# A change to a kernel

A Trainium2 kernel in raw Bass. Each change is traced through the code before it is run; then its result is given, and at the end why.

## The inputs

From the reference program:

~~~python
D_MODEL = 1024
BATCH = 1
SEQ = 512
DEPTH = 2
N_META = 16
CHUNK = 128
EPS = 1e-6
SSD_HEADS = 16
SSD_HEAD_DIM = 64
SSD_INNER = SSD_HEADS * SSD_HEAD_DIM
SSD_GROUPS = 4
SSD_STATE = 128
SSD_CONV = 4
SSD_XBC = SSD_INNER + 2 * SSD_GROUPS * SSD_STATE
RET_HEADS = 4
RET_QK_DIM = 256
RET_V_DIM = 256
RET_QK_WIDTH = RET_HEADS * RET_QK_DIM
RET_WIDTH = RET_HEADS * RET_V_DIM
SB_HEADS = 16
SB_HEAD_DIM = 64
SB_WIDTH = SB_HEADS * SB_HEAD_DIM
LRU_WIDTH = 1024
LRU_BLOCKS = 8
LRU_BLOCK = LRU_WIDTH // LRU_BLOCKS
LRU_CONV = 4
LRU_C = 8.0
FFN_DIM = 2816
FFN_CONV = 3
MIX0_IN = SSD_INNER + SSD_XBC + SSD_HEADS + 2 * RET_QK_WIDTH + 2 * RET_WIDTH
MIX0_OUT = SSD_INNER + RET_WIDTH
MIX1_IN = 3 * SB_WIDTH + 2 * LRU_WIDTH
MIX1_OUT = SB_WIDTH + LRU_WIDTH
kernel_name = 'hybrid_ssd_retention_stickbreak_rglru_block'
~~~

The reference program's inputs, by name, type and shape:

~~~text
x: float32 [1, 512, 1024]
meta_tokens: float32 [16, 1024]
l0_mix_norm: float32 [1024]
l0_w_in: float32 [1024, 7184]
l0_ssd_conv_w: float32 [4, 2048]
l0_ssd_conv_b: float32 [2048]
l0_ssd_dt_bias: float32 [16]
l0_ssd_a_log: float32 [16]
l0_ssd_d: float32 [16]
l0_ssd_norm: float32 [1024]
l0_ret_norm: float32 [1024]
l0_w_out: float32 [2048, 1024]
l0_ffn_norm: float32 [1024]
l0_ffn_w_in: float32 [1024, 5632]
l0_ffn_conv_w: float32 [3, 5632]
l0_ffn_conv_b: float32 [5632]
l0_ffn_w_out: float32 [2816, 1024]
l1_mix_norm: float32 [1024]
l1_w_in: float32 [1024, 5120]
l1_lru_conv_w: float32 [4, 1024]
l1_lru_conv_b: float32 [1024]
l1_lru_wa: float32 [8, 128, 128]
l1_lru_ba: float32 [1024]
l1_lru_wx: float32 [8, 128, 128]
l1_lru_bx: float32 [1024]
l1_lru_lambda: float32 [1024]
l1_w_out: float32 [2048, 1024]
l1_ffn_norm: float32 [1024]
l1_ffn_w_in: float32 [1024, 5632]
l1_ffn_conv_w: float32 [3, 5632]
l1_ffn_conv_b: float32 [5632]
l1_ffn_w_out: float32 [2816, 1024]
final_norm: float32 [1024]
~~~

## The kernel

This version passes the check below. Parts that the changes do not touch are left out, as marked.

~~~python
import concourse.bass as bass
from concourse import mybir
from contextlib import ExitStack
P = 128
D_MODEL, SEQ, N_META = 1024, 512, 16
T = SEQ + N_META
H2 = T // 2
FROM_MIX1, FROM_CONV1, FROM_OUT = 12, 14, N_META
KD = D_MODEL // P
EPS = 1e-6
SSD_HEADS, SSD_GROUPS, HEAD = 16, 4, 64
HPG = SSD_HEADS // SSD_GROUPS
RET_HEADS = 4
# ... lines 14 to 55 left out
NORMS = ("mix0", "ffn0", "mix1", "ffn1", "final")
W_DT, W_SSD, W_RET, W_OUT0, W_FI0, W_FO0 = 0, 1, 25, 57, 73, 117
W_L1, W_OUT1, W_FI1, W_FO1, W_END = 133, 173, 189, 233, 249
T_DT, T_SSD, T_RET, T_OUT0, T_FI0, T_FO0 = 0, 1, 25, 57, 73, 117
# ... lines 60 to 69 left out
class At:
    def __init__(self, a, i, c):
        self.a, self.i, self.c = a, i, c
        self.v = a * i + c
        self.par = c % 2
        self.half = (a // 2) * i + c // 2
def wait_count(eng, sem, n):
    if isinstance(n, int) and n <= 0:
        return
    eng.wait_ge(sem, n)
class Chain:
    def __init__(self, eng, sem):
        self.eng, self.sem, self.base, self.n = eng, sem, 0, 0
    def link(self, ins):
        ins.then_inc(self.sem, 1)
        self.n += 1
        self.eng.wait_ge(self.sem, self.base + self.n)
    def enter(self, i, lo, per):
        self.saved, self.per = self.base + self.n, per
        self.base, self.n = self.saved + per * (i - lo), 0
    def leave(self, lo, hi):
        assert self.n == self.per, f"{self.n} links in the loop's body, not {self.per}"
        self.base, self.n = self.saved + self.per * (hi - lo), 0
def build(nc, x_h, vec_h, cst_h, dec_h, w_dt, w_ssd, w_ret, w_out0, w_fi0, w_fo0, w_l1, w_out1, w_fi1, w_fo1,
# ... lines 94 to 97 left out
    with ctx:
        def sb(name, shape, dt=f32, where=ctx):
            return where.enter_context(nc.sbuf_tensor(name, shape, dt))
        def sem(name):
            return ctx.enter_context(nc.semaphore(name))
# ... lines 103 to 109 left out
        cst = sb("cst", [P, 5 * P])
# ... lines 111 to 113 left out
        neg_r = sb("neg_r", [P, 2, P], f32r)
        ident, ones = cst[:, 0:P], cst[:, P:2 * P]
        sq = sb("sq", [P, 2, T])
        acc = sb("acc", [P, T])
        rstd = sb("rstd", [P, T])
# ... lines 119 to 123 left out
        def scope():
            return ExitStack()
        with scope() as mix:
# ... lines 127 to 131 left out
            with scope() as s1:
# ... lines 133 to 146 left out
            with scope() as s2:
                rq = sb("rq", [P, 2, T], f32, s2)
                rk = sb("rk", [P, 2, T], f32, s2)
                rt = sb("rt", [P, T], f32, s2)
                v_tok = sb("v_tok", [P, NT, 256], f32, s2)
                sdec = sb("sdec", [P, CAUSAL], f32, s2)
                osq = sb("osq", [P, 2, T], f32, s2)
                rope = sb("rope", [P, 2, T], f32, s2)
# ... lines 155 to 160 stand in the diff
                q_turned, k_turned = (sb(n, [P, T], f32, s3) for n in ("q_turned", "k_turned"))
                vs, gt, xc, tr = vr[:, 0, :], vr[:, 1, :], gr[:, 0, :], gr[:, 1, :]
                ubx = ub[:, 0, 0:3 + T]
                gw = [sb(f"gw{s}", [P, 2 * P], f32, s3) for s in range(2)]
# ... lines 165 to 170 left out
                spare = slice(KD * P, KH * P)
# ... lines 172 to 176 left out
            with scope() as s4:
                y_hi = sb("y_hi", [P, KD, T], f32r, s4)
                y_lo = sb("y_lo", [P, KD, T], f32r, s4)
        with scope() as ffn:
            hid_hi = sb("hid_hi", [P, KF, T], f32r, ffn)
            hid_lo = sb("hid_lo", [P, KF, T], f32r, ffn)
            ubf = [sb(f"ubf{s}", [P, 2 + T], f32, ffn) for s in range(2)]
# ... lines 184 to 189 stand in the diff
            return ap.rearrange("p (h t) -> p h t", h=2)
        def flat(banks):
            return banks.rearrange("p b c -> p (b c)")
# ... lines 193 to 202 left out
        raw_in = [sem(f"raw_in{s}") for s in range(2)]
        hi_done, lo_done, unit_done = sem("hi_done"), sem("lo_done"), sem("unit_done")
        hn_free = sem("hn_free")
        pair_free = [sem(f"pair_free{s}") for s in range(2)]
# ... lines 207 to 212 stand in the diff
        cg_done, cu_done, sg_done = sem("cg_done"), sem("cu_done"), sem("sg_done")
        hidf_done, hhi_done, hlo_done = sem("hidf_done"), sem("hhi_done"), sem("hlo_done")
        final_done, out_done = sem("final_done"), sem("out_done")
        half_done, fadd_done, fsq_done, facc_done = (sem(n) for n in ("half_done", "fadd_done", "fsq_done", "facc_done"))
        fgain_done, fsum_done, froot_done, finv_done, fbc_done = (
            sem(n) for n in ("fgain_done", "fsum_done", "froot_done", "finv_done", "fbc_done"))
        dtx0_done, dtl_done, aexp_done, cs_done, cs_out = (sem(n) for n in ("dtx0_done", "dtl_done", "aexp_done", "cs_done", "cs_out"))
        dtx_done, dtT_done, dtok_done, bc_in = sem("dtx_done"), sem("dtT_done"), sem("dtok_done"), sem("bc_in")
        conv_done, silu_done, txs_done, xdt_done = (
            sem(n) for n in ("conv_done", "silu_done", "txs_done", "xdt_done"))
        cb_done, cbs_done = sem("cb_done"), sem("cbs_done")
        arg_done, e_done, cbm_done, m_done, y_done, yz_done = (
            sem(n) for n in ("arg_done", "e_done", "cbm_done", "m_done", "y_done", "yz_done"))
        ysq_done, ysum_done, ysums_done, yln_done, yrs_done, yout_done = (
            sem(n) for n in ("ysq_done", "ysum_done", "ysums_done", "yln_done", "yrs_done", "yout_done"))
        tab_in, rot_done, tv_done, vtok_done, sc_done, sdec_done = (
            sem(n) for n in ("tab_in", "rot_done", "tv_done", "vtok_done", "sc_done", "sdec_done"))
        o_done, osq_done, osum_done, osums_done, oln_done, ors_done, yg_done, yret_done, gs_done = (
            sem(n) for n in ("o_done", "osq_done", "osum_done", "osums_done", "oln_done", "ors_done", "yg_done",
                             "yret_done", "gs_done"))
        gw_in = [sem(f"gw_in{s}") for s in range(2)]
        xc_done, gates_done, tri_done, la_done, lb_done, root1_done = (
            sem(n) for n in ("xc_done", "gates_done", "tri_done", "la_done", "lb_done", "root1_done"))
        z_done, l_done, spf_done, suf_done, wb_done, w_done, pv_done = (
            sem(n) for n in ("z_done", "l_done", "spf_done", "suf_done", "wb_done", "w_done", "pv_done"))
        lm_done, tvs_done, svmain_done, svtok_done, ysb_done, gu_done, gth_done, ylru_done = (
            sem(n) for n in ("lm_done", "tvs_done", "svmain_done", "svtok_done", "ysb_done", "gu_done", "gth_done", "ylru_done"))
        sum_done, sphi_done, later_done, lathi_done, latlo_done = (
            sem(n) for n in ("sum_done", "sphi_done", "later_done", "lathi_done", "latlo_done"))
        turned_in = sem("turned_in")
        prep_done, spl_done, spl_ln, zero_done = sem("prep_done"), sem("spl_done"), sem("spl_ln"), sem("zero_done")
# ... lines 244 to 249 left out
        def _(sp):
# ... lines 251 to 253 left out
            for c, tiles in enumerate(H_TILES):
# ... lines 255 to 263 left out
            for c in range(8):
                unit(At(8, 0, W_RET + c), w_ret[c])
            with sp.Fori(1, RET_HEADS) as r:
                for c in range(8):
                    unit(At(8, r, W_RET + c), w_ret[8 * r + c])
# ... lines 269 to 272 left out
            stream(W_OUT0, 16, w_out0)
            stream(W_FI0, 2 * KF, w_fi0)
            stream(W_FO0, 16, w_fo0, KH)
            def turn_heads(i, b):
                if isinstance(i, int) and i == 0:
                    sp.wait_ge(zero_done, 1)
                for c, src, dst in ((0, qs[b % 2], q_turned), (1, ks[b % 2], k_turned)):
                    if isinstance(i, int):
                        t = At(10, i, T_L1 + 5 * b + c)
                        sp.wait_ge(pair_free[t.par], t.half + 1)
# ... lines 283 to 318 left out
        def _(pe):
            def gemm(w, t, rhs_hi, rhs_lo, k0=0, kt=KD, first=True, last=True, ready=None, after=None, t0=0,
                     freed=None, psum=None, width=P):
                psum = gp[t.par] if psum is None else psum
                pe.wait_ge(lo_done, w.v + 1)
                if first:
                    wait_count(pe, pair_free[t.par], t.half)
                for k in range(kt):
                    if ready is not None:
                        pe.wait_ge(ready[0], ready[1] + k0 + k + 1)
                    cols = slice(k * P, k * P + width)
                    for n, (wp, rp) in enumerate(((whi, rhs_hi), (whi, rhs_lo), (wlo, rhs_hi))):
# ... lines 331 to 336 left out
                    elif freed is not None:
                        ins.then_inc(freed, 1)
                    if after is not None:
                        after(k)
            def hgemm(w, t, ready=None, after=None, t0=0, freed=None):
                gemm(w, t, hn_hi, hn_lo, ready=ready, after=after, t0=t0, freed=freed)
            def sum_squares(n):
                pe.wait_ge(acc_done, KD * (n + 1))
# ... lines 345 to 352 stand in the diff
                        ins = pe.transpose(sp_[0:SZ[i], bank0 + i // 2, (i % 2) * 256 + c * P:(i % 2) * 256 + (c + 1) * P],
                                           src[:, c, P * i:P * i + SZ[i]], ident)
                ins.then_inc(done, 1)
            def causal(keys, queries, done, pieces):
                for j, q0, n, b, c0, _ in pieces:
                    for d, (kk, qq) in enumerate(zip(keys, queries)):
                        ins = pe.matmul(sp_[0:SZ[j], b, c0:c0 + n], kk[:, P * j:P * j + SZ[j]], qq[:, q0:q0 + n],
                                        start=d == 0, stop=d == len(keys) - 1)
                ins.then_inc(done, 1)
# ... lines 362 to 366 left out
            gemm(At(0, 0, W_DT), At(0, 0, T_DT), hn_hi, hn_lo, ready=(nlo_done, 0), psum=sp_[0:SSD_HEADS, 2:4, :],
                 width=SSD_HEADS)
            def norm_first(k):
                if k == 2:
                    pe.wait_ge(const_in, 16)
                    sum_squares(0)
            for c in range(6):
                hgemm(At(6, 0, W_SSD + c), At(6, 0, T_SSD + c), after=norm_first if c == 1 else None)
                if c == 3:
                    pe.wait_ge(cs_done, 1)
                    for n, src in enumerate((dtx, csr)):
# ... lines 378 to 382 left out
            def ssd_small(g, step):
                if step == 0:
# ... lines 385 to 387 left out
                if step == 1:
                    pe.wait_ge(xdt_done, g + 1)
                    causal([xcv[:, 2, :]], [xcv[:, 3, :]], cb_done, PIECES)
                if step in (3, 4):
                    ssd_values(g, step - 3)
            def ssd_values(g, c):
                pe.wait_ge(m_done, HPG * g + 2 * c + 2)
                for j in range(NT):
                    for q0, n, b in SSD_OUT[c]:
# ... lines 397 to 399 left out
                        for e in range(2):
                            rows = slice(HEAD * e, HEAD * (e + 1))
# ... lines 402 to 405 left out
            def ssd_sums(g):
                pe.wait_ge(ysum_done, g + 1)
                for h in range(2):
                    ins = pe.matmul(sp_[:, 3 * (1 - h), 0:H2], ones, acc[:, h * H2:(h + 1) * H2], start=True, stop=True)
# ... lines 410 to 412 left out
            def ssd_stage(g):
                for c in range(6):
                    later = c == 0 and not (isinstance(g, int) and g < 2)
                    hgemm(At(6, g, W_SSD + c), At(6, g, T_SSD + c), after=ssd_back(g - 2) if later else None)
# ... lines 417 to 429 left out
            def ret_small(r, step):
                if step == 0:
                    wait_count(pe, yret_done, r)
                    pe.wait_ge(pair_free[(T_RET + 5) % 2], (T_RET + 5) // 2 + 1 + 4 * r)
                    to_tokens(vr, 0, tv_done)
                if step == 2:
                    pe.wait_ge(vtok_done, r + 1)
                    pe.wait_ge(rot_done, 2 * (r + 1))
                    causal([rk[:, 0, :], rk[:, 1, :]], [rq[:, 0, :], rq[:, 1, :]], sc_done, RET_PIECES)
                if step == 4:
# ... lines 440 to 451 stand in the diff
                if c < 5:
# ... lines 453 to 465 stand in the diff
                    for kh in range(per):
                        gemm(At(2 * per, i, wb + per * s + kh), At(2, i, tb + s), rhs_hi, rhs_lo, k0=kh * kt, kt=kt,
                             first=kh == 0, last=kh == per - 1, ready=ready if first_pair and s == 0 else None,
# ... lines 469 to 476 left out
            def ffn_in(wb, tb, n, t0=0):
                for s in range(2):
                    hgemm(At(2, 0, wb + s), At(2, 0, tb + s), ready=(nlo_done, KD * n) if s == 0 else None,
                          after=norm_behind(n) if s == 0 else None, t0=t0)
                with pe.Fori(1, KF) as i:
                    for s in range(2):
                        hgemm(At(2, i, wb + s), At(2, i, tb + s), t0=t0)
            project(W_OUT0 + KD, T_OUT0 + KD, y_hi, y_lo, KD, (ylo_done, KD), per=1)
# ... lines 485 to 503 left out
            def suffix(n, e):
# ... lines 505 to 507 left out
                for k, (bk, c0, w, at) in enumerate(OWN_BANKS):
                    pe.wait_ge(sphi_done, 3 * head + k + 1)
                    pe.matmul(sp_[:, bk, c0:c0 + w], neg_r[:, 0, :], sp_hi[:, at:at + w], start=False, stop=True,
                              skip_group_check=True)
                pe.wait_ge(spf_done, head + 1)
                for bk, c0, w, at in OWN_BANKS:
                    pe.matmul(sp_[:, bk, c0:c0 + w], neg_r[:, 0, :], sp_lo[:, at:at + w], start=False, stop=True,
                              skip_group_check=True)
                pe.wait_ge(lathi_done, 3 * head + 3)
                for bk, c0, w, _, part in LATER_BANKS:
                    pe.matmul(sp_[:, bk, c0:c0 + w], neg_r[:, 1, :], later_hi[part][:, 0:w], start=False, stop=True,
                              skip_group_check=True)
                pe.wait_ge(latlo_done, 3 * head + 3)
                for bk, c0, w, _, part in LATER_BANKS:
                    ins = pe.matmul(sp_[:, bk, c0:c0 + w], neg_r[:, 1, :], later_lo[part][:, 0:w], start=False,
                                    stop=True, skip_group_check=True)
                ins.then_inc(suf_done, 1)
            def head_rows(e):
                return slice(HEAD * e, HEAD * (e + 1))
# ... lines 527 to 578 left out
            def l1_block(i, b, freed=None):
                for c in range(5):
                    def after(k):
                        l1_small(i, b, c, k)
                    hgemm(At(10, i, W_L1 + 5 * (b + 1) + c), At(10, i, T_L1 + 5 * (b + 1) + c), after=after,
                          t0=l1_from(c), freed=freed if c == 4 else None)
            for c in range(5):
                hgemm(At(10, 0, W_L1 + c), At(10, 0, T_L1 + c), ready=(nlo_done, 2 * KD) if c == 0 else None,
                      after=norm_behind(2) if c == 0 else None, t0=l1_from(c))
# ... lines 588 to 592 left out
            l1_block(3, 0, freed=hn_free)
            for c in range(KD):
                def after(k):
                    if 0 < c < 6:
                        l1_small(3, 1, c - 1, k)
                    if c == 6 and k == 3:
                        suffix(7, 1)
                    if c == 7 and k == 0:
                        values_first(7, 1)
                        values(7, 1)
                hgemm(At(0, 0, W_OUT1 + c), At(0, 0, T_OUT1 + c), ready=(ylo_done, 2 * KD) if c == 0 else None,
                      after=after, t0=FROM_MIX1)
            project(W_OUT1 + KD, T_OUT1 + KD, y_hi, y_lo, KD, (ylo_done, 3 * KD), per=1, t0=FROM_MIX1)
            ffn_in(W_FI1, T_FI1, 3, t0=FROM_MIX1)
            project(W_FO1, T_FO1, hid_hi, hid_lo, KH, (hlo_done, KF), t0=FROM_OUT, whole=False)
            def last_sums(h, src, start, stop):
                for i in range(2):
                    at = LAST_HALVES[h].start + P * i
                    ins = pe.matmul(sp_[:, 2 * h, i:i + 1], src[:, at:at + P], ones[:, 0:1], start=start and i == 0,
# ... lines 612 to 619 left out
            def last_tile(h, after):
                t = At(0, 0, T_FO1 + KD - 1)
                wait_count(pe, pair_free[t.par], t.half)
                for k in range(KF):
# ... lines 624 to 626 left out
                    cols = slice(k % KH * P, (k % KH + 1) * P)
                    for n, (wp, rp) in enumerate(((whi, hid_hi), (whi, hid_lo), (wlo, hid_hi))):
# ... lines 629 to 632 left out
                    after(k)
            def behind_first_half(k):
                if k == 5:
                    pe.wait_ge(facc_done, 1)
                    last_sums(0, acc, True, True).then_inc(fsum_done, 1)
                if k == 9:
                    last_spread(0)
                if k == KF - 2:
                    pe.wait_ge(acc_done, 5 * KD - 1)
                    last_sums(1, acc, True, False)
# ... lines 643 to 648 left out
        def _(act):
            ch = Chain(act, a_seq)
            def split_hi(w, kt=KD):
                act.wait_ge(raw_in[w.par], 16 * (w.half + 1))
                wait_count(act, unit_done, w.v - 1)
                act.activation(whi[w.par][:, 0:kt * P], raw[w.par][:, 0:kt * P], ACT.Copy).then_inc(hi_done, 1)
                act.wait_ge(hi_done, w.v + 1)
            def gained(n, m):
                act.activation(hn_hi[:, m, :], hT[:, m, :], ACT.Copy, scale=pcol(NORMS[n], m)).then_inc(nhi_done, 1)
# ... lines 658 to 666 stand in the diff
            def dt_cols(w):
                return w[:, 0:KD * P].rearrange("p (k c) -> p k c", c=P)[:, :, 0:SSD_HEADS]
            act.dma_start(vec[:, 0:KD], vec_h[:, 0:KD]).then_inc(gain_in, 16)
            act.wait_ge(prep_done, 1)
            act.activation(idle_a[:, 1:2], eps_col[:], ACT.Ln)
            act.wait_ge(gain_in, 16)
            for m in range(KD):
# ... lines 674 to 676 left out
                if m == 1:
                    act.wait_ge(raw_in[0], 16)
                    act.activation(dt_cols(whi[0]), dt_cols(raw[0]), ACT.Copy).then_inc(hi_done, 1)
            act.dma_start(cst[:], cst_h[:, 0:5 * P]).then_inc(const_in, 16)
# ... lines 681 to 693 left out
            act.activation(nspt[:], nspt[:], ACT.Exp, scale=-1.0)
            ch.link(act.activation(dtl, dtl, ACT.Exp, scale=-1.0))
            split_hi(At(6, 0, W_SSD + 3))
            act.activation(dtl, dtl, ACT.Ln, bias=1.0).then_inc(dtl_done, 1)
            act.activation(nspt[:], nspt[:], ACT.Ln, bias=1.0).then_inc(spl_ln, 1)
# ... lines 699 to 710 left out
            def ssd_small(g, step):
                if step == 0:
                    act.wait_ge(pair_free[(T_SSD + 5) % 2], (T_SSD + 5) // 2 + 1 + 3 * g)
                    act.activation(zc[:, 1, :], zc[:, 1, :], ACT.Silu).then_inc(silu_done, 1)
                if step == 1:
                    for h in range(2):
                        decay(g, h)
                if step == 2:
                    act.wait_ge(cb_done, g + 1)
                    for b, n, at in BANKS:
                        act.activation(cbs[:, at:at + n], sp_[:, b, 0:n], ACT.Copy)
                    act.activation(cbs[0:SZ[4], FULL:CAUSAL], sp_[0:SZ[4], 2, 416:432], ACT.Copy).then_inc(cbs_done, 1)
                if step == 4:
                    for h in range(2, 4):
                        decay(g, h)
                if step == 5:
# ... lines 727 to 729 left out
                if step == 6:
                    act.wait_ge(ysums_done, g + 1)
                    for h in range(2):
                        ins = act.activation(acc[:, h * H2:(h + 1) * H2], sp_[:, 3 * (1 - h), 0:H2], ACT.Ln,
                                             scale=1.0 / 256, bias=eps_col[:, 0:1])
                    ins.then_inc(yln_done, 1)
                if step == 7:
                    act.wait_ge(yln_done, g + 1)
                    act.activation(acc[:], acc[:], ACT.Exp, scale=-0.5).then_inc(yrs_done, 1)
# ... lines 739 to 772 left out
            def ret_gate(r, c):
                t = At(8, r, T_RET + 6 + c)
                act.wait_ge(pair_free[t.par], t.half + 1)
                act.activation(gr[:, c, :], gr[:, c, :], ACT.Silu).then_inc(gs_done, 1)
            def ret_small(r, step):
                if step == 5:
                    wait_count(act, osum_done, r)
                    for c in range(2):
                        act.wait_ge(o_done, 2 * r + c + 1)
                        for q0, n, b in MIXED[c]:
# ... lines 783 to 791 stand in the diff
                    act.activation(idle_a[:, 3:4], eps_col[:], ACT.Silu)
            for c in range(8):
                back = {0: SSD_GROUPS - 2, 6: SSD_GROUPS - 1}
                if c == 0:
# ... lines 796 to 798 left out
                split_hi(At(8, 0, W_RET + c + 1))
# ... lines 800 to 809 left out
            def ret_stage(r):
                for c in range(8):
                    split_hi(At(8, r, W_RET + c + 1))
# ... lines 813 to 818 left out
            with act.Fori(2, RET_HEADS) as r:
                ret_stage(r)
            def y_early(L, wb):
                for k, y in enumerate(EARLY[L]):
                    if k < KD - 1:
                        act.wait_ge(hn_free, (KD - 1) * (RET_HEADS - 2 + L) + k + 1)
                    else:
                        act.wait_ge(unit_done, wb)
                    act.activation(hn_hi[:, k, :], yT[:, y, :], ACT.Copy).then_inc(yhi_done, 1)
                split_hi(At(0, 0, wb + 1))
            def y_late(L, tiles):
                for k in tiles:
                    act.activation(y_hi[:, k, :], yT[:, LATE[L][k], :], ACT.Copy).then_inc(yhi_done, 1)
            y_early(0, W_OUT0)
            ret_gate(RET_HEADS - 1, 1)
            for c in range(1, 8):
                split_hi(At(0, 0, W_OUT0 + c + 1))
                ret_small(RET_HEADS - 1, c)
                if c == 6:
                    act.wait_ge(osum_done, RET_HEADS)
                    y_late(0, range(6))
            def project(wb, tb, kt, n, per=2, following=True):
                def tile(i, s, m, last=False):
# ... lines 842 to 850 left out
                    act.wait_ge(pair_free[t.par], t.half + 1)
# ... lines 852 to 854 left out
                    else:
                        act.wait_ge(sq_done, KD * n + m + 1)
                        act.activation(hT[:, m, N_META:T], hT[:, m, N_META:T], ACT.Copy,
                                       scale=pcol(NORMS[n], m)).then_inc(fgain_done, 1)
# ... lines 859 to 865 left out
            def ffn_in(wb, tb, L):
                n = slice(FROM_CONV1 * L, T)
# ... lines 868 to 870 left out
                def hid(i):
                    act.wait_ge(hidf_done, KF * L + i)
                    act.activation(hid_hi[:, i - 1, n], hidf[:, n], ACT.Copy).then_inc(hhi_done, 1)
# ... lines 874 to 883 left out
                split_hi(At(2, KF, wb + 1), KH)
                gate(KF)
                hid(KF)
            act.wait_ge(yret_done, RET_HEADS)
# ... lines 888 to 897 stand in the diff
            def soft(n, e, between, behind=None):
                act.wait_ge(z_done, 2 * n + e + 1)
                for b, w, at in reversed(SB_BANKS):
                    ins = act.activation(lbuf[:, at:at + w], sp_[:, b, 0:w], ACT.Abs)
                ch.link(ins)
                ch.link(act.activation(lbuf[:], lbuf[:], ACT.Exp, scale=-1.0))
                between()
                for b, w, at in reversed(SB_BANKS):
                    act.activation(lbuf[:, at:at + w], lbuf[:, at:at + w], ACT.Ln, bias=1.0).then_inc(l_done, 1)
                if behind is not None:
                    behind()
                for k, (b, w, at) in enumerate(reversed(SB_BANKS)):
                    act.wait_ge(sum_done, 3 * (2 * n + e) + k + 1)
                    act.activation(sp_hi[:, at:at + w], spb[:, at:at + w], ACT.Copy).then_inc(sphi_done, 1)
                act.wait_ge(later_done, 2 * n + e + 1)
                for _, _, w, at, part in LATER_BANKS:
                    act.activation(later_hi[part][:, 0:w], later[:, at:at + w], ACT.Copy).then_inc(lathi_done, 1)
# ... lines 915 to 926 left out
            def l1_gates(n):
                act.wait_ge(gates_done, n + 1)
                wait_count(act, lm_done, n)
                for gate, dst in enumerate((tr, ti)):
                    for t0, w, bk, c0 in GATE_PIECES[gate]:
                        ins = act.activation(dst[:, t0:t0 + w], sp_[:, bk, c0:c0 + w], ACT.Tanh, scale=0.5,
# ... lines 933 to 936 left out
                act.activation(lt[:], tr, ACT.Tanh, scale=nsp_col(n), bias=nsp_col(n))
                act.activation(la, tr, ACT.Exp, scale=nsp_col(n), bias=nsp_col(n)).then_inc(la_done, 1)
                act.wait_ge(gu_done, n + 1)
                act.activation(ge, ge, ACT.Tanh, scale=GELU_C).then_inc(gth_done, 1)
            def l1_v(n, b):
                act.wait_ge(tvs_done, n + 1)
                wait_count(act, pv_done, n - 1)
                act.activation(sv_tok[b][:, 0:4, :], sp_[:, 3, :].rearrange("p (i c) -> p i c", c=P),
                               ACT.Copy).then_inc(svmain_done, 1)
            def l1_v_last(n, b):
                for e, (bk, c0) in enumerate(V_LAST):
                    ins = act.activation(sv_tok[b][:, 4, HEAD * e:HEAD * (e + 1)], sp_[:, bk, c0:c0 + HEAD],
                                         ACT.Copy)
                ins.then_inc(svtok_done, 1)
            def l1_first_out(n):
                act.activation(yT[:, n, 0:N_META], sp_[:, 1, FIRST], ACT.Copy)
            def l1_heads_out(n):
                act.wait_ge(pv_done, n + 1)
                act.activation(yT[:, n, N_META:T], sp_[:, 3, :], ACT.Copy).then_inc(ysb_done, 1)
# ... lines 956 to 961 left out
            def lru_root(n):
                act.wait_ge(lb_done, n + 1)
                act.activation(lb[:], lb[:], ACT.Sqrt, scale=-0.25).then_inc(root1_done, 1)
# ... lines 965 to 1012 left out
            act.wait_ge(ysb_done, 8)
            act.wait_ge(ylru_done, 8)
            y_late(1, range(6))
# ... lines 1016 to 1021 stand in the diff
            project(W_FO1, T_FO1, KH, 4, following=False)
            act.activation(idle_a[:, 1:2], eps_col[:], ACT.Sqrt)
            act.wait_ge(acc_done, 5 * KD - 2)
            for h, toks in enumerate(LAST_HALVES):
# ... lines 1026 to 1028 left out
                act.activation(hT[:, KD - 1, toks], hT[:, KD - 1, toks], ACT.Copy,
                               scale=pcol(NORMS[4], KD - 1)).then_inc(fgain_done, 1)
                act.wait_ge(fsum_done, h + 1)
                act.activation(frs[:, 2 * h:2 * h + 2], sp_[:, 2 * h, 0:2], ACT.Sqrt, scale=1.0 / D_MODEL,
# ... lines 1033 to 1036 left out
        def _(ve):
            ch = Chain(ve, v_seq)
            def split_lo(w, kt=KD):
                ve.wait_ge(hi_done, w.v + 1)
                n = slice(0, kt * P)
                ve.tensor_tensor(wlo[w.par][:, n], raw[w.par][:, n], whi[w.par][:, n].bitcast(f32),
                                 ALU.subtract).then_inc(lo_done, 1)
                ve.wait_ge(lo_done, w.v + 1)
            def gained(n, m):
                ve.wait_ge(nhi_done, KD * n + m + 1)
                ve.scalar_tensor_tensor(hn_lo[:, m, :], hT[:, m, :], pcol(NORMS[n], m), hn_hi[:, m, :].bitcast(f32),
                                        ALU.mult, ALU.subtract).then_inc(nlo_done, 1)
            def add_squares(n, m, s, first=False):
                ve.wait_ge(sq_done, KD * n + m + 1)
                if first:
                    wait_count(ve, ssq_done, n)
                    ve.tensor_copy(acc[:], sq[:, s, :]).then_inc(acc_done, 1)
# ... lines 1054 to 1059 stand in the diff
                return w[:, 0:KD * P].rearrange("p (k c) -> p k c", c=P)[:, :, 0:SSD_HEADS]
            def evacuate(w, t, dst, scale=None, t0=0):
                ve.wait_ge(unit_done, w.v + 1)
                if scale is None:
                    ins = ve.tensor_tensor(dst, gout(t.par, t0), rstd[:, t0:T], ALU.mult)
                else:
                    ins = ve.scalar_tensor_tensor(dst, gout(t.par, t0), scale, rstd[:, t0:T], ALU.mult, ALU.mult)
                ins.then_inc(pair_free[t.par], 1)
            def conv(dst, src, taps, w0, b0, link, done, t0=0):
# ... lines 1069 to 1074 left out
                ins.then_inc(done, 1)
# ... lines 1076 to 1081 left out
            for m in range(KD):
# ... lines 1083 to 1085 left out
                if m == 1:
                    ve.wait_ge(hi_done, 1)
                    ve.tensor_tensor(dt_cols(wlo[0]), dt_cols(raw[0]), dt_cols(whi[0]).bitcast(f32),
                                     ALU.subtract).then_inc(lo_done, 1)
# ... lines 1090 to 1097 left out
            def dt_in():
                ve.wait_ge(unit_done, 1)
                ve.tensor_tensor(dtx, flat(sp_[0:16, 2:4, :])[:, 256:256 + T], rstd[0:16, :],
# ... lines 1101 to 1116 left out
            def ssd_conv(g, c):
                t = At(6, g, T_SSD + c)
                ve.wait_ge(pair_free[t.par], t.half + 1)
# ... lines 1120 to 1154 left out
            def add_pair(g):
                ve.wait_ge(ysq_done, 2 * g + 2)
                ve.tensor_tensor(acc[:], xs[:, 0, :], xs[:, 1, :], ALU.add).then_inc(ysum_done, 1)
            def norm_out(g):
                ve.wait_ge(yrs_done, g + 1)
                for c in range(2):
                    ins = ve.scalar_tensor_tensor(yT[:, 2 * g + c, :], yb[:, c, :], pcol("ssd_norm", 2 * g + c), acc[:],
# ... lines 1162 to 1171 left out
            for c in range(5):
# ... lines 1173 to 1179 left out
                if c == 3:
                    ve.wait_ge(dtT_done, 1)
                    for n, (dst, sign) in enumerate(((dt_tok, 1.0), (ncs_tok, -1.0))):
# ... lines 1183 to 1189 left out
                else:
                    for e in range(2):
                        rows = slice(HEAD * e, HEAD * (e + 1))
                        ve.tensor_copy(dcol[rows, :], vec[rows, COLS["ssd_d"] + e:COLS["ssd_d"] + SSD_HEADS:2])
            def later_constants():
                ve.wait_ge(const_in, 16)
                ve.tensor_copy(ident_b[:], ident)
                ve.tensor_copy(never[:], cst[:, 4 * P:5 * P])
                for at in (0, 272):
                    ve.tensor_copy(never2[:, at:at + P], cst[:, 4 * P:5 * P])
                last = slice(5 * P - N_META, 5 * P)
# ... lines 1201 to 1207 stand in the diff
                ve.wait_ge(spl_ln, 1)
                ch.link(ve.tensor_tensor(nsp[:], nsp[:], nspt[:], ALU.add))
                ve.tensor_scalar(nsp[:], nsp[:], -0.5 * LRU_C, None, ALU.mult).then_inc(spl_done, 1)
# ... lines 1211 to 1246 left out
            def ssd_stage(g):
                for c in range(6):
                    ssd_slot(g - 1, c, At(6, g, W_SSD + c + 1),
                             lambda t: ssd_tile(g - 1, 5) if t < 0 else ssd_tile(g, t), lambda t: ssd_conv(g, t))
# ... lines 1251 to 1256 stand in the diff
                ssd_stage(g)
            ch.leave(2, SSD_GROUPS)
            def ret_tile(r, c):
# ... lines 1260 to 1265 left out
                else:
                    wait_count(ve, yg_done, 2 * r)
                evacuate(At(8, r, W_RET + c), At(8, r, T_RET + c), (qr, kr, vr, gr)[c // 2][:, c % 2, :])
            def rotate(r, dst, src, last_tile, link):
                t = At(8, r, T_RET + last_tile)
                ve.wait_ge(pair_free[t.par], t.half + 1)
# ... lines 1272 to 1275 left out
                link(ve.tensor_tensor(dst[:, 0, :], dst[:, 0, :], rt[:], ALU.subtract))
# ... lines 1277 to 1279 left out
            def ret_small(r, step):
                if step == 1:
# ... lines 1282 to 1292 left out
                    for i in range(NT):
                        ins = ve.tensor_scalar(v_tok[0:SZ[i], i, :], v_in[i], mv[0:SZ[i], i, 0:1], None, ALU.subtract)
                    ins.then_inc(vtok_done, 1)
                if step == 3:
# ... lines 1297 to 1302 left out
                if step == 5:
                    ve.wait_ge(gs_done, 2 * (r + 1))
                    for c in range(2):
                        ve.wait_ge(osq_done, 2 * r + c + 1)
                        gain = pcol("ret_norm", 2 * r + c)
                        for q0, n, b in MIXED[c]:
                            ins = ve.scalar_tensor_tensor(yT[:, 8 + 2 * r + c, q0:q0 + n], sp_[:, b, 0:n], gain,
# ... lines 1310 to 1315 stand in the diff
                    for c in range(2):
                        y = yT[:, 8 + 2 * r + c, :]
                        ins = ve.tensor_tensor(y, y, acc[:], ALU.mult)
                    ins.then_inc(yret_done, 1)
            def ret_stage(r):
                for c in range(8):
                    split_lo(At(8, r, W_RET + c + 1))
# ... lines 1323 to 1336 left out
            for c in range(8):
                ssd_slot(SSD_GROUPS - 1, c, At(8, 0, W_RET + c + 1),
# ... lines 1339 to 1345 left out
            with ve.Fori(2, RET_HEADS) as r:
                ch.enter(r, 2, 8)
                ret_stage(r)
            ch.leave(2, RET_HEADS)
            def y_low(dst_hi, dst_lo, k, y, count):
                ve.wait_ge(yhi_done, count + k + 1)
                ve.tensor_tensor(dst_lo[:, k, :], yT[:, y, :], dst_hi[:, k, :].bitcast(f32),
                                 ALU.subtract).then_inc(ylo_done, 1)
            def y_early(L, between):
                for k, y in enumerate(EARLY[L]):
# ... lines 1356 to 1365 left out
            y_early(0, lambda: ret_tile(RET_HEADS - 1, 7))
            split_lo(At(0, 0, W_OUT0 + 1))
            for c in range(1, 8):
                split_lo(At(0, 0, W_OUT0 + c + 1))
                add_tile(At(0, 0, W_OUT0 + c - 1), At(0, 0, T_OUT0 + c - 1), c - 1)
                ret_small(RET_HEADS - 1, c)
                if c == 6:
                    ve.wait_ge(osum_done, RET_HEADS)
# ... lines 1374 to 1395 left out
            def ffn_in(wb, tb, L):
                t0 = FROM_MIX1 * L
                kept = slice(FROM_CONV1 * L, T)
                def f_conv(i, half, dst, done):
                    t = At(2, i, tb + half)
                    wait_count(ve, (cg_done, cu_done)[half], KF * L + i)
                    evacuate(At(2, i, wb + half), t, ubf[half][:, 2 + t0:2 + T], t0=t0)
                    ve.wait_ge(pair_free[t.par], t.half + 1)
                    ct = i + KF * half
                    conv(dst[:], ubf[half], 3, lambda k: pcol(f"f{L}_cw", 3 * ct + k), pcol(f"f{L}_cb", ct),
                         ch.link, done, t0=FROM_CONV1 * L)
# ... lines 1407 to 1411 left out
                def lo(i):
                    ve.wait_ge(hhi_done, KF * L + i)
                    ve.tensor_tensor(hid_lo[:, i - 1, kept], hidf[:, kept], hid_hi[:, i - 1, kept].bitcast(f32),
                                     ALU.subtract).then_inc(hlo_done, 1)
# ... lines 1416 to 1421 left out
                def pair(i, kt=KD):
# ... lines 1423 to 1426 left out
                    lo(i)
# ... lines 1428 to 1433 left out
                split_lo(At(2, KF, wb + 1), KH)
                slot_a(KF)
                lo(KF)
            y_late(0, range(6, 8))
# ... lines 1438 to 1447 stand in the diff
                first = 3 * (2 * n + e)
                def add(k):
                    b, w, at = SB_BANKS[2 - k]
# ... lines 1451 to 1469 left out
                for k, (_, _, w, at) in enumerate(OWN_BANKS):
                    ve.wait_ge(sphi_done, first + k + 1)
                    ins = ve.tensor_tensor(sp_lo[:, at:at + w], spb[:, at:at + w], sp_hi[:, at:at + w].bitcast(f32),
                                           ALU.subtract)
                ins.then_inc(spf_done, 1)
                for k, (_, _, w, at, part) in enumerate(LATER_BANKS):
                    ve.wait_ge(lathi_done, first + k + 1)
                    ve.tensor_tensor(later_lo[part][:, 0:w], later[:, at:at + w], later_hi[part][:, 0:w].bitcast(f32),
                                     ALU.subtract).then_inc(latlo_done, 1)
# ... lines 1479 to 1490 left out
            def lru_in(i, b):
                n = 2 * i + b
                t = At(10, i, T_L1 + 5 * b + 4)
                ve.wait_ge(pair_free[t.par], t.half + 1)
# ... lines 1495 to 1510 left out
            def lru_out(n):
# ... lines 1512 to 1514 left out
                ch.link(ve.tensor_tensor_scan(acc[:], la, lb[:], 0.0, ALU.mult, ALU.add))
                ve.scalar_tensor_tensor(yT[:, 8 + n, :], ge, 0.5, acc[:], ALU.mult, ALU.mult).then_inc(ylru_done, 1)
# ... lines 1517 to 1572 left out
            add_tile(At(0, 0, W_OUT1 + 6), At(0, 0, T_OUT1 + 6), 6, FROM_MIX1)
            split_lo(At(0, 0, W_OUT1 + 8))
            y_late(1, range(6))
            add_tile(At(0, 0, W_OUT1 + 7), At(0, 0, T_OUT1 + 7), 7, FROM_MIX1)
# ... lines 1577 to 1582 stand in the diff
            project(W_FO1, T_FO1, KH, 4, following=False, t0=FROM_OUT)
            for h, toks in enumerate(LAST_HALVES):
                ve.wait_ge(half_done, h + 1)
                ve.tensor_tensor(hT[:, KD - 1, toks], gp[(T_FO1 + KD - 1) % 2][:, h, 0:256], hT[:, KD - 1, toks],
                                 ALU.add).then_inc(fadd_done, 1)
                if h == 0:
                    ve.wait_ge(fsq_done, 1)
                    ve.wait_ge(acc_done, 5 * KD - 1)
                    ve.tensor_tensor(acc[:, toks], acc[:, toks], sq[:, 1, toks], ALU.add).then_inc(facc_done, 1)
# ... lines 1592 to 1601 left out
        def _(po):
            def await_count(sem_, n, k=0):
                po.wait_ge(sem_, n)
                po.tensor_tensor(idle_g[:, k:k + 1], eps_col[:], eps_col[:], ALU.mult)
            def mask(buf, done):
                for j in range(NT):
                    blk = buf[0:SZ[j], OFF[j]:OFF[j] + SZ[j]]
                    ins = po.affine_select(out=blk, in_=blk, compare_op=ALU.is_ge, fill=0.0, base=0,
                                           pattern=[[1, SZ[j]]], channel_multiplier=-1)
                ins.then_inc(done, 1)
            po.wait_ge(prep_done, 1)
            with po.Fori(0, SSD_GROUPS) as g:
# ... lines 1614 to 1619 stand in the diff
            po.memset(ubx[:, 0:3], 0.0)
            for gap in (slice(WJ[1], LATER1), slice(LATER1 + WJ[2], LATER2), slice(LATER2 + WJ[3], LATER3)):
                ins = po.memset(later[:, gap], 0.0)
            ins.then_inc(zero_done, 1)
def kernel(**inputs):
# ... lines 1625 to 1659 left out
    half = P
    inv = (1.0 / (f(10000.0) ** (np.arange(half, dtype=f) / f(half - 1)))).astype(f)
    ang = (np.arange(T, dtype=f)[None, :] * inv[:, None]).astype(f)
    tri = (np.arange(P)[:, None] >= np.arange(P)[None, :]).astype(f)
    cst_h = np.concatenate([np.eye(P, dtype=f), np.ones((P, P), f), -tri, -np.ones((P, P), f), -1e30 * tri, np.cos(ang),
                            np.sin(ang)],
                           1).astype(f)
    log_gamma = np.log1p(-np.exp2(-5.0 - np.arange(RET_HEADS)))
# ... lines 1668 to 1675 left out
    ret_cols = [q0 + 1024 * n + 256 * r + P * d for r in range(RET_HEADS) for n in range(4) for d in range(2)]
# ... lines 1677 to 1679 left out
    def out_units(w, layer):
        rows = w.reshape(16, P, D_MODEL)
        return np.concatenate([units(rows[list(half)].reshape(-1, D_MODEL), oc, [KD])
                               for half in (EARLY[layer], LATE[layer])])
# ... lines 1684 to 1690 left out
    named = {f"in_{n}": v for n, v in enumerate(arrays)}
# ... lines 1692 to 1696 left out
    return np.ascontiguousarray(got.transpose(2, 1, 0).reshape(1, SEQ, D_MODEL))
~~~

## The check

Each version is built for the chip and then run in the instruction-level simulator with its race detector on. The run must end, and the outputs must be finite and agree with the reference within bounds. A version can fail by a data race, a semaphore race, a deadlock, NaN or inf, wrong values, a read of memory that it has not written, or a refusal by the build. The simulator fills memory that was never written with NaN and refuses most reads of bytes that still belong to an earlier tile. The race detector takes semaphore waits and drains, with what follows from them, as order. Queue order serves between TensorE's matmuls and transposes, except in the row-tile case below; on another engine it does not order a compute instruction's write after an earlier compute instruction's read, whatever the distance. It also counts as data races, when nothing orders them, two engines on one PSUM bank and 32-partition quadrant, reads included; two matmuls from different row tiles of one tiling mode into one bank and quadrant; and two Pool instructions in which different Q7 cores both read or both write the same 16 partitions, the cores being counted from each operand's start partition. A wait on an engine's compute instruction covers its earlier compute instructions. Most reads of SBUF or PSUM bytes last written under another tensor's name are refused, padding included.

## Change 1, to the kernel above

~~~diff
--- before.py
+++ after.py
@@ -155,6 +155,9 @@
                 rdec = sb("rdec", [P, RET_HEADS, T], f32, s2)
                 stats = sb("stats", [P, NT, 6], f32, s2)
                 mv = sb("mv", [P, NT, 2], f32, s2)
+                osum_hi, osum_lo = (sb(n, [P, T], f32r, s2) for n in ("osum_hi", "osum_lo"))
+            with scope() as s0:
+                mix1_hi, mix1_lo = (sb(n, [P, T], f32r, s0) for n in ("mix1_hi", "mix1_lo"))
             with scope() as s3:
                 qs = [sb(f"qs{s}", [P, T], f32, s3) for s in range(2)]
                 ks = [sb(f"ks{s}", [P, T], f32, s3) for s in range(2)]
@@ -184,6 +187,8 @@
             cg = sb("cg", [P, T], f32, ffn)
             cu = sb("cu", [P, T], f32, ffn)
             hidf = sb("hidf", [P, T], f32, ffn)
+            ffn_hi, ffn_lo = (sb(n, [P, T], f32r, ffn) for n in ("ffn_hi", "ffn_lo"))
+        sum_hi, sum_lo = (None, ffn_hi, mix1_hi, ffn_hi), (None, ffn_lo, mix1_lo, ffn_lo)
         gp = [ctx.enter_context(nc.psum_tensor(f"gp{s}", [P, 2, 512], f32)) for s in range(2)]
         sp_ = ctx.enter_context(nc.psum_tensor("small", [P, 4, 512], f32))
         def halves(ap):
@@ -207,6 +212,9 @@
         zeros_done, gain_in, vec_in, const_in = sem("zeros_done"), sem("gain_in"), sem("vec_in"), sem("const_in")
         h_in = [sem(f"h_in{c}") for c in range(KD // 2 + 1)]
         sq_done, acc_done, ssq_done, normln_done = (sem(n) for n in ("sq_done", "acc_done", "ssq_done", "normln_done"))
+        acchi_done, acclo_done, osumhi_done, osumlo_done = (
+            sem(n) for n in ("acchi_done", "acclo_done", "osumhi_done", "osumlo_done"))
+        negr_done = sem("negr_done")
         rstd_done, nhi_done, nlo_done = sem("rstd_done"), sem("nhi_done"), sem("nlo_done")
         v_seq, a_seq = sem("v_seq"), sem("a_seq")
         yhi_done, ylo_done = sem("yhi_done"), sem("ylo_done")
@@ -345,8 +353,18 @@
                 for h in range(2):
                     ins = pe.matmul(sp_[:, h, 0:H2], ones, acc[:, h * H2:(h + 1) * H2], start=True, stop=True)
                 ins.then_inc(ssq_done, 1)
+            def negated_sums(hi, lo, done):
+                for h in range(2):
+                    half = slice(h * H2, (h + 1) * H2)
+                    for p, part in enumerate((hi, lo)):
+                        ins = pe.matmul(sp_[:, h, 0:H2], neg_r[:, 1, :], part[:, half], start=p == 0, stop=p == 1)
+                ins.then_inc(done, 1)
             def norm_behind(n):
-                return lambda k: sum_squares(n) if k == 3 else None
+                def after(k):
+                    if k == 5:
+                        pe.wait_ge(acclo_done, n)
+                        negated_sums(sum_hi[n], sum_lo[n], ssq_done)
+                return after
             def to_tokens(src, bank0, done):
                 for i in range(NT):
                     for c in range(2):
@@ -440,12 +458,14 @@
                     pe.wait_ge(sdec_done, r + 1)
                     for c in range(2):
                         ret_values(c).then_inc(o_done, 1)
-                if step == 5:
-                    pe.wait_ge(yg_done, 2 * (r + 1))
-                    pe.wait_ge(osum_done, r + 1)
-                    for h in range(2):
-                        ins = pe.matmul(sp_[:, h, 0:H2], ones, acc[:, h * H2:(h + 1) * H2], start=True, stop=True)
-                    ins.then_inc(osums_done, 1)
+            def ret_sums(r):
+                def after(k):
+                    if k == 2:
+                        pe.wait_ge(yg_done, 2 * (r + 1))
+                        pe.wait_ge(negr_done, 1)
+                        pe.wait_ge(osumlo_done, r + 1)
+                        negated_sums(osum_hi, osum_lo, osums_done)
+                return after
             for c in range(8):
                 hgemm(At(8, 0, W_RET + c), At(8, 0, T_RET + c),
                       after=ssd_back({0: SSD_GROUPS - 2, 6: SSD_GROUPS - 1}[c]) if c in (0, 6) else None)
@@ -453,13 +473,15 @@
                     ssd_small(SSD_GROUPS - 1, c)
             def ret_stage(r):
                 for c in range(8):
-                    hgemm(At(8, r, W_RET + c), At(8, r, T_RET + c), freed=hn_free if c == 7 else None)
+                    hgemm(At(8, r, W_RET + c), At(8, r, T_RET + c), freed=hn_free if c == 7 else None,
+                          after=ret_sums(r - 1) if c == 6 else None)
                     ret_small(r - 1, c)
             ret_stage(1)
             with pe.Fori(2, RET_HEADS) as r:
                 ret_stage(r)
             for c in range(8):
-                hgemm(At(0, 0, W_OUT0 + c), At(0, 0, T_OUT0 + c), ready=(ylo_done, 0) if c == 0 else None)
+                hgemm(At(0, 0, W_OUT0 + c), At(0, 0, T_OUT0 + c), ready=(ylo_done, 0) if c == 0 else None,
+                      after=ret_sums(RET_HEADS - 1) if c == 6 else None)
                 ret_small(RET_HEADS - 1, c)
             def project(wb, tb, rhs_hi, rhs_lo, kt, ready, per=2, t0=0, whole=True):
                 def tile(i, s, first_pair):
@@ -658,9 +680,12 @@
             def square(n, m, s):
                 wait_count(act, acc_done, KD * n + m - 1)
                 act.activation(sq[:, s, :], hT[:, m, :], ACT.Square).then_inc(sq_done, 1)
+            def sums_hi(n):
+                act.wait_ge(acc_done, KD * (n + 1))
+                act.activation(sum_hi[n][:], acc[:], ACT.Copy).then_inc(acchi_done, 1)
             def inverse_root(n):
                 act.wait_ge(ssq_done, n + 1)
-                act.activation(halves(rstd[:]), sp_[:, 0:2, 0:H2], ACT.Ln, scale=1.0 / D_MODEL,
+                act.activation(halves(rstd[:]), sp_[:, 0:2, 0:H2], ACT.Ln, scale=(-1.0 if n else 1.0) / D_MODEL,
                                bias=eps_col[:, 0:1]).then_inc(normln_done, 1)
                 act.wait_ge(normln_done, n + 1)
                 act.activation(rstd[:], rstd[:], ACT.Exp, scale=-0.5).then_inc(rstd_done, 1)
@@ -783,9 +808,11 @@
                             ins = act.activation(osq[:, c, q0:q0 + n], sp_[:, b, 0:n], ACT.Square)
                         ins.then_inc(osq_done, 1)
                     act.activation(idle_a[:, 2:3], eps_col[:], ACT.Ln)
+                    act.wait_ge(osum_done, r + 1)
+                    act.activation(osum_hi[:], acc[:], ACT.Copy).then_inc(osumhi_done, 1)
                 if step == 6:
                     act.wait_ge(osums_done, r + 1)
-                    act.activation(halves(acc[:]), sp_[:, 0:2, 0:H2], ACT.Ln, scale=1.0 / 256,
+                    act.activation(halves(acc[:]), sp_[:, 0:2, 0:H2], ACT.Ln, scale=-1.0 / 256,
                                    bias=eps_col[:, 0:1]).then_inc(oln_done, 1)
                     act.wait_ge(oln_done, r + 1)
                     act.activation(acc[:], acc[:], ACT.Exp, scale=-0.5).then_inc(ors_done, 1)
@@ -888,10 +915,12 @@
             y_late(0, range(6, 8))
             split_hi(At(0, 0, W_OUT0 + KD + 1))
             project(W_OUT0 + KD, T_OUT0 + KD, KD, 1, per=1)
+            sums_hi(1)
             split_hi(At(2, 0, W_FI0 + 1))
             inverse_root(1)
             ffn_in(W_FI0, T_FI0, 0)
             project(W_FO0, T_FO0, KH, 2)
+            sums_hi(2)
             split_hi(At(10, 0, W_L1 + 1))
             inverse_root(2)
             act.wait_ge(spl_done, 1)
@@ -1016,6 +1045,7 @@
             split_hi(At(0, 0, W_OUT1 + KD + 1))
             y_late(1, range(6, 8))
             project(W_OUT1 + KD, T_OUT1 + KD, KD, 3, per=1)
+            sums_hi(3)
             split_hi(At(2, 0, W_FI1 + 1))
             inverse_root(3)
             ffn_in(W_FI1, T_FI1, 1)
@@ -1054,6 +1084,9 @@
                 else:
                     ve.wait_ge(acc_done, KD * n + m)
                     ve.tensor_tensor(acc[:], acc[:], sq[:, s, :], ALU.add).then_inc(acc_done, 1)
+            def sums_lo(n):
+                ve.wait_ge(acchi_done, n)
+                ve.tensor_tensor(sum_lo[n][:], acc[:], sum_hi[n][:].bitcast(f32), ALU.subtract).then_inc(acclo_done, 1)
             def inverse_root(n):
                 ve.wait_ge(rstd_done, n + 1)
             def dt_cols(w):
@@ -1201,7 +1234,6 @@
                 ve.tensor_scalar(never2[:, 416:432], cst[:, last], cst[:, 5 * P - N_META:5 * P - N_META + 1], -1e30,
                                      ALU.subtract, ALU.add)
                 ve.tensor_copy(never2[:, 432:448], cst[:, 4 * P:4 * P + N_META])
-                ve.tensor_copy(neg_r[:], cst[:, 2 * P:4 * P].rearrange("p (a c) -> p a c", a=2))
                 ve.tensor_scalar(hb[:, 0, :], pcol("lru_ba", 0, 8), 0.5, None, ALU.mult)
                 ve.tensor_scalar(hb[:, 1, :], pcol("lru_bx", 0, 8), 0.5, None, ALU.mult)
                 ch.link(ve.tensor_scalar(nsp[:], pcol("lru_lam", 0, 8), -1.0, 0.0, ALU.mult, ALU.max))
@@ -1251,6 +1283,8 @@
                     if c == 1 and not (isinstance(g, int) and g < 2):
                         norm_out(g - 2)
             ve.wait_ge(dtok_done, 1)
+            ve.wait_ge(const_in, 16)
+            ve.tensor_copy(neg_r[:], cst[:, 2 * P:4 * P].rearrange("p (a c) -> p a c", a=2)).then_inc(negr_done, 1)
             ssd_stage(1)
             with ve.Fori(2, SSD_GROUPS) as g:
                 ch.enter(g, 2, 14)
@@ -1310,6 +1344,8 @@
                                                           gr[:, c, q0:q0 + n], ALU.mult, ALU.mult)
                         ins.then_inc(yg_done, 1)
                     ve.tensor_tensor(acc[:], osq[:, 0, :], osq[:, 1, :], ALU.add).then_inc(osum_done, 1)
+                    ve.wait_ge(osumhi_done, r + 1)
+                    ve.tensor_tensor(osum_lo[:], acc[:], osum_hi[:].bitcast(f32), ALU.subtract).then_inc(osumlo_done, 1)
                 if step == 7:
                     ve.wait_ge(ors_done, r + 1)
                     ve.wait_ge(yg_done, 2 * (r + 1))
@@ -1438,10 +1474,12 @@
             add_tile(At(0, 0, W_OUT0 + 7), At(0, 0, T_OUT0 + 7), 7)
             split_lo(At(0, 0, W_OUT0 + KD + 1))
             project(W_OUT0 + KD, T_OUT0 + KD, KD, 1, per=1)
+            sums_lo(1)
             split_lo(At(2, 0, W_FI0 + 1))
             inverse_root(1)
             ffn_in(W_FI0, T_FI0, 0)
             project(W_FO0, T_FO0, KH, 2)
+            sums_lo(2)
             split_lo(At(10, 0, W_L1 + 1))
             inverse_root(2)
             def soft(n, e, between=None):
@@ -1577,6 +1615,7 @@
             split_lo(At(0, 0, W_OUT1 + KD + 1))
             y_late(1, range(6, 8))
             project(W_OUT1 + KD, T_OUT1 + KD, KD, 3, per=1, t0=FROM_MIX1)
+            sums_lo(3)
             split_lo(At(2, 0, W_FI1 + 1))
             inverse_root(3)
             ffn_in(W_FI1, T_FI1, 1)
@@ -1614,6 +1653,7 @@
                 await_count(cbs_done, g + 1)
                 mask(cbs, cbm_done)
             po.wait_ge(nlo_done, 3 * KD)
+            po.wait_ge(ssq_done, 3)
             for s in range(2):
                 po.memset(qs[s][:, 0:FROM_MIX1], 0.0)
             po.memset(gt[:, 0:FROM_MIX1], 0.0)
~~~

### Trace

1. Hunks in order.
 - Allocation: `osum_hi/osum_lo` at the end of `s2`. `mix1_hi/mix1_lo` in a new `s0` that closes before `s3`. `ffn_hi/ffn_lo` at the end of `ffn`. The tables `sum_hi/sum_lo` are indexed by n.
 - Semaphores: `acchi_done`, `acclo_done`, `osumhi_done`, `osumlo_done`, `negr_done`.
 - PE: `negated_sums` into `sp_` banks 0 and 1, at k 5 of a norm's first tile. Retention sums move from after tile 5 into tile 6, k 2 (`ret_sums`).
 - ACT: `sums_hi`, a copy into `osum_hi`, negated Ln scales.
 - VE: `sums_lo`, `osum_lo`, and `neg_r` copied earlier.
 - Pool: an added wait on `ssq_done` 3.

2. Arithmetic. `cst_h` begins with eye, ones, -tri, -ones, -1e30·tri. `neg_r` holds columns 2P:4P, so `neg_r[:, 1, :]` is all -1. Banks hold -sum, and the scales `-1.0/D_MODEL` and `-1.0/256` restore the sign before eps. For n = 0, `sum_squares(0)` still uses `ones`, and `(-1.0 if n else 1.0)` gives +1. Hi plus lo keeps the rounding residue, and -1 is exact, so values agree closely.

3. Accumulation. For each h, hi has `start=True` and lo has `start=False`. Bank h holds only that group while it is open; the projection around it accumulates in `gp`. The Trainium skill's PSUM page says the first-matmul flag clears the whole bank on the written quadrants. Here the clear for h=1 is in another bank, so the h=0 result stands. 264 fp32 columns fit one bank. Operands are f32r on both sides, written as f32r by ACT and VE, the same pattern as `whi/wlo`.

4. Is `neg_r` ready? VE writes it after `wait_ge(const_in, 16)`, which covers `cst[:, 0:5*P]`. PE waits `negr_done` 1 in `ret_sums` for head 0, before every negated sum and every `suffix`; PE order carries it onward. The buffer belongs to no inner scope. The copy was not linked in the chain, so link counts of 14 and 8 are unaffected.

5. Retention trip r=0, in stage 1. ACT step 5 squares both tiles (`osq_done` 1, 2), then waits `osum_done` 1. VE waits those, gates into `yT`, adds `osq` into `acc` (`osum_done` 1), then waits `osumhi_done` 1. ACT copies; VE subtracts (`osumlo_done` 1). PE in tile 6 at k 2 waits `yg_done` 2, `negr_done` 1, `osumlo_done` 1. ACT step 6 waits `osums_done` 1. Does a cycle arise? PE needs unit 6 split, which VE does first in slot 5, and the `gp` pair of tile 4. VE's wait needs only ACT step 5, which needs `o_done` from PE step 4, already behind tile 4. No instruction of slot 5 waits for PE tile 6. The middle trip r=1 raises these to 4, 1, 2. The last trip, in W_OUT0 tile 6, has 8, 1, 4, with ACT step 6 in its slot 6. The chain stays acyclic.

6. Overwrites of `acc` in that stage. ACT reads `acc` for `osum_hi`, VE reads it for `osum_lo`, and ACT Ln later writes it. Same-queue order would not order ACT's write after ACT's read, but the chain `osumhi_done` → VE, `osumlo_done` → PE, `osums_done` → ACT does. Rewriting `osum_hi` at head r: VE step 7 of r-1 waited `ors_done`, which follows `osums_done`, and ACT then waits VE's `osum_done` r+1. PE's reads are thus finished.

7. Banks 0 and 1 at the retention sums: ACT's square reads precede `osq_done`, which VE waits before its gating reads, and PE waits `yg_done`. Next writer is `to_tokens` behind `yret_done` for heads 0 to 2, and after the last head norm 1's `negated_sums` behind `acclo_done` 1, in both cases after ACT's Ln. No collision results.

8. Bytes of `osum_*` against scopes sharing the base. `s2` up to `rdec` is rq 4224, rk 4224, rt 2112, v_tok 5120, sdec 5440 (1360 columns), osq 4224, rope 4224, rdec 8448: 38016, then stats and mv. `y_hi` plus `y_lo` of `s4` span 33792 from that base. Early `y_late(0, range(6))` therefore cannot reach `osum_*`, even though tile 6's sums may be recent. Could `s1` data be live under it? ACT writes after `osum_done`, by which VE has finished group 3, having itself waited on ACT and through it on PE's `o_done`. Those waits cover the earlier instructions.

9. Norm 1. ACT `sums_hi(1)` waits `acc_done` 16, and VE `sums_lo(1)` waits `acchi_done` 1. PE waits `acclo_done` 1 in tile 0, k 5 of 8. VE's last add must come inside `project`, since only a sum, a split and the root wait follow it. Neither engine's `project` depends on the later split. `ffn_hi` may cover mix bytes, but `acc_done` 16 follows all second-half projections, so y and retention buffers are finished. For n=3 the same holds with `acc_done` 32 and `acclo_done` 3. The removed PE wait on `acc_done` is implied by `acclo_done`.

10. Norm 2, the unusual buffer. `s0` closes before `s3`, so `mix1_hi` lies on `qs[0]` and `mix1_lo` on `qs[1]`, 2112 bytes each. Before: these bytes lie in `ffn`'s hidden buffers, read by the W_FO0 projection; `acc_done` 24 follows it. After: who writes `qs` first? VE's q evacuation needs `rstd_done` 3, which follows `ssq_done` 3. Pool's `memset(qs[s][:, 0:FROM_MIX1])` formerly waited only `nlo_done` 24, which would collide; `po.wait_ge(ssq_done, 3)` closes that. PE's count is then exactly three (n = 0, 1, 2), and it depends on no `zero_done`. `turn_heads` waits `zero_done`. All T columns of both parts are written before reading.

11. `acc` between norms: `add_squares(..., first=True)` waits `ssq_done` n, behind both split reads. For n = 2, `lru_out` writes `acc` only after rstd.

12. Space. `ffn` grows 4224 bytes to hid 92928, ubf 4240, three conv buffers 6336, pair 4224: 107728. Common buffers are partly in left-out lines, so a total cannot be formed. `s0` adds nothing to the peak beyond `s3`.

13. Weighing. No fault followed from the printed lines. The residual risks are the unseen space total and left-out lines of `ret_stage`. The riskiest access is `mix1_*` under `qs`, closed by `po.wait_ge(ssq_done, 3)` and `rstd_done`. The forecast is that it passes.

Verdict before the run: it passes the check (chance of passing: 84 in 100).

### Result

The version passed the check. It also gave the right result on a Trainium2 chip.

## Why change 1 passed

A near version failed with a data race:

~~~text
RaceCondition: Single-core race (core 0)
WRITE(qs0) without proper synchronization with prior op READ(mix1_hi) which is DVE instruction #922, but this WRITE is only synchronized with DVE instructions through #921.
Prior Instruction I-12114 : DVE TensorTensor wait:S[acchi_done]>=2 out=[dt.float32r@mix1_lo_set:[[528, 128], [1, 528]]] in=[dt.float32@acc_set:[[528, 128], [1, 528]], dt.float32@mix1_hi_set:[[528, 128], [1, 528]]] op=AluOpType.subtract  update:S[acclo_done]++1
Current Instruction I-13598 :  PL Memset wait:S[nlo_done]>=24 out=[dt.float32@qs0_set:[[528, 128], [1, 12]]] mode=Const constant=0 
  Fi
~~~

From that version to this one:

~~~diff
--- before.py
+++ after.py
@@ -1654,4 +1654,5 @@
                 mask(cbs, cbm_done)
             po.wait_ge(nlo_done, 3 * KD)
+            po.wait_ge(ssq_done, 3)
             for s in range(2):
                 po.memset(qs[s][:, 0:FROM_MIX1], 0.0)
~~~

The easiest place to break was the pair `mix1_hi, mix1_lo`. Their scope `s0` closes before `s3` opens, so they share bytes with `qs`. The message shows `mix1_hi` under `qs0`; that `mix1_lo` lies under `qs1` follows from equal shapes and order.

`sums_lo(2)` reads `mix1_hi` and raises `acclo_done` to 2. In the near version Pool's memset of `qs0` waited for `nlo_done` at least 24. The last of those 24 comes from the gained tiles of norm 2, ahead of the subtract. The message says exactly this: the memset is ordered with DVE through #921, and the read is #922.

The added `po.wait_ge(ssq_done, 3)` closes it. PE's third increment sits on the last matmul of `negated_sums(sum_hi[2], sum_lo[2], ssq_done)`. That follows `pe.wait_ge(acclo_done, n)` with n = 2, hence the subtract, and it also follows PE's own reads of both parts.

The deciding rule comes from the message and the check: a wait on an engine's compute instruction covers that instruction and its earlier compute instructions, not a later one on the same engine. The Trainium skill's overview agrees that engines run unsynchronized and order only through semaphores. The chip's right result is for this version; no chip run of the near version is shown.

The trace in hindsight. The forecast was right. Step 10 decided it: it placed `mix1_hi` on `qs[0]`, saw that `nlo_done` 24 would not cover the split, and named `po.wait_ge(ssq_done, 3)` as the closing line. The near version's message confirms that collision for `qs0`. Recounted, 38016, 33792 and 107728 bytes and the waits 8, 1, 4 all hold. Step 12 left the space total open, and the build settles it. Step 9's order inside `project`, step 10's placing of the hidden buffers and step 11's remark on `lru_out` rested partly on left-out lines; the pass raises no objection to them.

To carry over. When a new buffer is put under bytes that another engine fills early, check that this engine's wait follows the last read of the new buffer, and not just an earlier instruction of the reading engine.
